# A change to a kernel

A Trainium2 kernel in raw Bass. Each change is traced through the code before it is run; then its result is given, and at the end why.

## The inputs

From the reference program:

~~~python
D_MODEL = 1024
BATCH = 1
SEQ = 2048
DEPTH = 1
DEC_BATCH = 1
DEC_SEQ = 64
PAST_LEN = 512
CHUNK = 64
EPS = 1e-6
GLA_HEADS = 4
GLA_DK = 64
GLA_DV = 128
GLA_KW = GLA_HEADS * GLA_DK
GLA_VW = GLA_HEADS * GLA_DV
GLA_RANK = 16
GLA_TAU = 16.0
POOL_WINDOWS = (2, 4, 8, 16)
POOL_GROUPS = 4
POOL_GW = 128
POOL_W = POOL_GROUPS * POOL_GW
POOL_BUF = 15
GDN_HEADS = 4
GDN_DK = 128
GDN_DV = 128
GDN_KW = GDN_HEADS * GDN_DK
GDN_VW = GDN_HEADS * GDN_DV
CONV_W = 4
GDN_CONV_CH = 2 * GDN_KW + GDN_VW
N_BRANCH = 3
SPLIT_SIZES = (GLA_KW, GLA_KW, GLA_VW, GLA_RANK, GLA_VW,
               POOL_W, POOL_W,
               GDN_CONV_CH, GDN_HEADS, GDN_HEADS, GDN_VW,
               N_BRANCH * D_MODEL)
D_IN = sum(SPLIT_SIZES)
kernel_name = 'hybrid_gla_pool_gdn_stream_step'
_drawn_inputs = setup_inputs
def setup_inputs(seed: int = 0) -> dict:
    key = jax.random.key(seed)
    ks = jax.random.split(key, 24)
    f32 = jnp.float32
    def nrm(k, shape, scale):
        return jax.random.normal(k, shape, f32) * scale
    dt = jnp.exp(jax.random.uniform(ks[21], (DEPTH, GDN_HEADS), f32, math.log(1e-3), math.log(1e-1)))
    return {
        'x_prompt': nrm(ks[0], (BATCH, SEQ, D_MODEL), 1.0),
        'x_sample': nrm(ks[1], (DEC_BATCH, DEC_SEQ, D_MODEL), 1.0),
        'state_gla': nrm(ks[2], (DEPTH, DEC_BATCH, GLA_HEADS, GLA_DK, GLA_DV), 0.3),
        'state_gdn': nrm(ks[3], (DEPTH, DEC_BATCH, GDN_HEADS, GDN_DK, GDN_DV), 0.1),
        'cache_gdn_conv': nrm(ks[4], (DEPTH, DEC_BATCH, CONV_W - 1, GDN_CONV_CH), 1.0),
        'cache_pool': nrm(ks[5], (DEPTH, DEC_BATCH, POOL_BUF, POOL_W), 1.0),
        'norm_pre': 1.0 + nrm(ks[6], (DEPTH, D_MODEL), 0.05),
        'w_in': nrm(ks[7], (DEPTH, D_MODEL, D_IN), D_MODEL ** -0.5),
        'gla_wf2': nrm(ks[8], (DEPTH, GLA_RANK, GLA_KW), GLA_RANK ** -0.5),
        'gla_bf': nrm(ks[9], (DEPTH, GLA_KW), 0.1),
        'gla_norm': 1.0 + nrm(ks[10], (DEPTH, GLA_VW), 0.05),
        'gla_wo': nrm(ks[11], (DEPTH, GLA_VW, D_MODEL), GLA_VW ** -0.5),
        'pool_w': nrm(ks[12], (DEPTH, POOL_GROUPS, POOL_GW, POOL_GW), POOL_GW ** -0.5),
        'pool_scale': 1.0 + nrm(ks[13], (DEPTH, POOL_W), 0.1),
        'pool_wo': nrm(ks[14], (DEPTH, POOL_W, D_MODEL), POOL_W ** -0.5),
        'gdn_conv': nrm(ks[15], (DEPTH, CONV_W, GDN_CONV_CH), CONV_W ** -0.5),
        'gdn_a_log': jnp.log(jax.random.uniform(ks[16], (DEPTH, GDN_HEADS), f32, 1.0, 16.0)),
        'gdn_dt_bias': dt + jnp.log(-jnp.expm1(-dt)),
        'gdn_norm': 1.0 + nrm(ks[17], (DEPTH, GDN_VW), 0.05),
        'gdn_wo': nrm(ks[18], (DEPTH, GDN_VW, D_MODEL), GDN_VW ** -0.5),
        'w_out': nrm(ks[19], (DEPTH, D_MODEL, D_MODEL), D_MODEL ** -0.5),
        'norm_post': 1.0 + nrm(ks[20], (DEPTH, D_MODEL), 0.05),
    }
def setup_inputs(seed=0):
    import zlib
    import numpy as np
    out = dict(_drawn_inputs(seed))
    spreads = {}
    factors = {}
    for name, (base, spread) in spreads.items():
        noise = np.random.default_rng([zlib.crc32(name.encode()), seed]).standard_normal(out[name].shape)
        drawn = base * np.exp(spread * noise) if base else spread * noise
        out[name] = jnp.asarray(drawn.astype(out[name].dtype))
    for name, factor in factors.items():
        out[name] = (out[name] * factor).astype(out[name].dtype)
    return out
~~~

## The kernel

This version passes the check below. Parts that the changes do not touch are left out, as marked.

~~~python
from contextlib import ExitStack
import concourse.bass as bass
from concourse import mybir
F32 = mybir.dt.float32
F32R = mybir.dt.float32r
ALU = mybir.AluOpType
ACT = mybir.ActivationFunctionType
P = 128
DM = 1024
KD = DM // P
NP_ = 2048
NS_ = 64
NT = NP_ + NS_
TILES = 6
TW = NT // TILES
HEADS = 4
CHUNKS = NP_ // P
# ... lines 18 to 20 left out
LEVELS = 7
# ... lines 22 to 40 left out
LATE_GATES = CHUNKS
HALF_TOKENS = NT // 2
EARLY_GATES = 24 - LATE_GATES
F_LATE = F_GATE + EARLY_GATES
# ... lines 45 to 48 left out
A_GATE = A_CONV + 12
# ... lines 50 to 93 left out
    def load(self, sp, d, c, p, n=P):
        feat = d["feat"]
        sp.dma_start(self.inputs[:, p, :, 0:n], feat[:, R_GLA_K:R_END, bass.ds(c * P, n)]).then_inc(self.landed[p], 16)
        for half in range(2):
            rows = slice(HALF * half, HALF * half + HALF)
            sp.dma_start(self.q_pad[rows, p, half::2, 0:n],
                         feat[rows, R_GLA_Q:R_GLA_Q + 2, bass.ds(c * P, n)]).then_inc(self.landed[p], 16)
# ... lines 101 to 105 left out
        self.hi = sb("w_hi", [P, 2, KD, P], F32R)
        self.lo = sb("w_lo", [P, 2, KD, P], F32R)
# ... lines 108 to 111 left out
        self.split_ready = held.add(nc.alloc_semaphore("w_split"))
    def load(self, sp, d, f, p):
        sp.dma_start(self.raw[:, p], d["w_in"][bass.ds(f, 1)].rearrange("a p n -> p (a n)")) \
            .then_inc(self.landed[p], 16)
    def split(self, nc, pool, i, f, p):
        pool.wait_ge(self.landed[p], i * 16 + 16)
        raw = self.raw[:, p].rearrange("p (k m) -> p k m", k=KD)
        zeros = self.zero[:, 0:1].rearrange("p (a b) -> p a b", b=1).to_broadcast([P, KD, P])
        nc.gpsimd.tensor_tensor(self.hi[:, p], raw, zeros, ALU.add).then_inc(self.high_ready, 1)
        pool.wait_ge(self.high_ready, f + 1)
        nc.gpsimd.tensor_tensor(self.lo[:, p], raw, self.hi[:, p].bitcast(F32),
                                ALU.subtract).then_inc(self.split_ready, 1)
# ... lines 124 to 131 left out
        first = max(start, middle)
# ... lines 133 to 139 left out
        now = []
# ... lines 141 to 144 left out
def project_phase(nc, d, hi, lo, consts, weights, first):
    with ExitStack() as ctx, Held(nc) as held:
        def sb(name, shape, dt=F32):
            return ctx.enter_context(nc.sbuf_tensor(name, shape, dt))
        def sem(name):
            return held.add(nc.alloc_semaphore(name))
        w_hi, w_lo = weights.hi, weights.lo
# ... lines 152 to 156 left out
        Y = sb("row_y", [P, 2, ROW])
# ... lines 158 to 172 left out
        dense = ctx.enter_context(nc.psum_tensor("dense", [P, 2, 512], F32))
# ... lines 174 to 191 left out
        w_split = weights.split_ready
        dense_ready = sem("dense_ready")
        act_free = sem("act_free")
# ... lines 195 to 221 left out
        gate_stored = [sem("gate_stored0"), sem("gate_stored1")]
        feat, gates, outs = d["feat"], d["gates"], d["branch_out"]
        PARAMS = 12 * 16
        with nc.Block() as block:
            @block.gpsimd
            def _(pool):
                nc.gpsimd.memset(weights.zero[:, :], 0.0).then_inc(weights.zero_set, 1)
                pool.wait_ge(weights.zero_set, 1)
                for f in range(2):
                    weights.split(nc, pool, 0, f, f)
                for p in range(2):
                    pool.wait_ge(dense_ready, 2 * TILES - 1 + p)
                    weights.split(nc, pool, 1, 2 + p, p)
                with pool.Fori(2, F_LATE // 2) as i:
                    for p in range(2):
                        pool.wait_ge(dense_ready, i * (2 * TILES) + (p - 1) * TILES)
# ... lines 238 to 245 stand in the diff
                    pe.wait_ge(w_split, f + 1)
                    for t in range(TILES):
                        if ahead_of_tile is not None:
# ... lines 249 to 254 left out
                        for k in range(KD):
                            cols = slice(t % 3 * TW, (t % 3 + 1) * TW)
# ... lines 257 to 266 left out
                def forget_gates(b):
                    for t in range(TILES):
                        n = b * TILES + t
                        at_least(pe, side_free, n - 1)
                        nc.tensor.matmul(side[:, n % 2, 0:TW], wf2[:, b * P:(b + 1) * P],
                                         X[0:16, 0, t * TW:(t + 1) * TW], start=True, stop=True) \
                            .then_inc(side_ready, 1)
# ... lines 274 to 353 left out
                with pe.Fori(1, 3) as i:
                    conv_project(i * 2 + 2, 1, square_sums(i * 2))
# ... lines 356 to 364 stand in the diff
                    for t in range(TILES):
                        act.wait_ge(dense_ready, f * TILES + (t + 1))
                        write(t, dense[:, t % 2, 0:TW])
# ... lines 368 to 523 left out
                def gate_block(i, f, p, between=None):
                    def write(t, tile):
                        nc.scalar.copy(Y[:, p, t * TW:(t + 1) * TW], tile).then_inc(act_free, 1)
# ... lines 527 to 533 left out
# ... lines 534 to 543 stand in the diff
# ... lines 544 to 551 left out
                def low(t):
                    dve.wait_ge(hi_ready, t + 1)
                    for half, cols, own in norm_pieces(t):
                        last = nc.vector.tensor_tensor(lo[half][:, :, cols], turned[:, t % 2, :, own],
# ... lines 556 to 618 left out
                def step(ins):
                    steps[0] += 1
                    ins.then_inc(pool_step, 1)
                    dve.wait_ge(pool_step, steps[0])
# ... lines 623 to 739 left out
            def _(sp):
# ... lines 741 to 769 left out
                def load_next(f, p):
                    sp.wait_ge(w_split, f + 1)
                    weights.load(sp, d, f + 2, p)
                def store(dst, row, ready, count, stored):
                    sp.wait_ge(ready, count)
                    sp.dma_start(dst, row).then_inc(stored, 16)
# ... lines 776 to 824 left out
                with sp.Fori(0, EARLY_GATES // 2 - 2) as i:
                    for p in (1, 0):
                        load_next(i * 2 + (F_GATE + 3 - p), p)
                        sp.wait_ge(act_free, i * (2 * TILES) + (A_GATE + 2 - p) * TILES)
                        sp.dma_start(gates[:, bass.ds(i * 2 + (1 - p), 1)].rearrange("p a n -> p (a n)"),
# ... lines 830 to 850 stand in the diff
    with ExitStack() as ctx, Held(nc) as held:
        def sb(name, shape, dt=F32):
            return ctx.enter_context(nc.sbuf_tensor(name, shape, dt))
        def bank(name, shape=(P, HEADS, P)):
            return ctx.enter_context(nc.psum_tensor(name, list(shape), F32))
# ... lines 856 to 875 left out
        state = sb("state", [P, HEADS, P])
        f_last = sb("f_last", [P, 2, 2])
        F = sb("F", [P, LEVELS + 2, 2, P])
# ... lines 879 to 885 left out
        gla_state = sb("gla_state", [P, HEADS, P])
# ... lines 887 to 891 left out
        out_sb = [sb("out_gdn", [P, HEADS, P]), sb("out_gla", [P, HEADS, P])]
# ... lines 893 to 914 left out
        z_ready = held.add(nc.alloc_semaphore("z_ready"))
        z_taken = held.add(nc.alloc_semaphore("z_taken"))
        xt_products = held.add(nc.alloc_semaphore("xt_products"))
        xt_updated = held.add(nc.alloc_semaphore("xt_updated"))
        x_turned = held.add(nc.alloc_semaphore("x_turned"))
        x_taken = held.add(nc.alloc_semaphore("x_taken"))
        pairs_ready = held.add(nc.alloc_semaphore("pairs_ready"))
        pairs_masked = held.add(nc.alloc_semaphore("pairs_masked"))
        att_added = held.add(nc.alloc_semaphore("att_added"))
        h_landed = [held.add(nc.alloc_semaphore(f"h_landed{t}")) for t in range(3)]
        h_good = [held.add(nc.alloc_semaphore(f"h_good{t}")) for t in range(3)]
        gate_w_split = weights.split_ready
        def slot(r):
            return (F_LATE + r) % 2
        gate_ready = held.add(nc.alloc_semaphore("gate_ready"))
        gate_taken = held.add(nc.alloc_semaphore("gate_taken"))
        gate_stored = [held.add(nc.alloc_semaphore(f"late_gate_stored{p}")) for p in range(2)]
# ... lines 932 to 934 left out
        state_landed = held.add(nc.alloc_semaphore("state_landed"))
        state_stored = held.add(nc.alloc_semaphore("state_stored"))
        state_zero = held.add(nc.alloc_semaphore("state_zero"))
        out_stored = held.add(nc.alloc_semaphore("out_stored"))
        outg_stored = held.add(nc.alloc_semaphore("outg_stored"))
        feat, outs, gates = d["feat"], d["branch_out"], d["gates"]
        def now(eng, name, c):
            eng.wait_ge(S[name], c + (2 if name in EARLY else 1))
        def before(eng, name, c):
            assert name in EARLY, name
            eng.wait_ge(S[name], c + 1)
        def preload(eng, names):
            for name in names:
                if name in EARLY:
                    eng.sem_inc(S[name], 1)
        def half_of(h):
            return slice(64 * (h % 2), 64 * (h % 2) + 64)
        def levels_of(n):
            return n.bit_length() - 1
        with nc.Block() as block:
            @block.sync
            def _(sp):
                def load_rows(c, p, n=P):
                    g = feat[AT_G:AT_G + HEADS, R_GB, bass.ds(c * P, n)]
                    sp.dma_start(g_row[:, p, :, 0:n], g.rearrange("(a h) t -> a h t", a=1)
                                 .to_broadcast([P, HEADS, n])).then_inc(row_landed[p], 16)
                def load(c, p, n=P):
                    first.load(sp, d, c, p, n)
                    load_rows(c, p, n)
                def load_h(t):
                    cols = slice(t * TW, (t + 1) * TW)
                    for part, h in enumerate((h_hi, h_lo)):
# ... lines 967 to 976 stand in the diff
                        if swap and r == 1:
# ... lines 978 to 1065 stand in the diff
                def decay_turn(c, i, p, n):
                    pe.wait_ge(in_landed[p], i * 48 + 48)
                    transpose(ring[0][0:n, 2], inputs[:, p, R_GB - R_GLA_K, 0:n], ident).then_inc(S["gbt"], 1)
                def chunk(this, then):
# ... lines 1070 to 1084 stand in the diff
                            w = gate_w_lo if part == 2 else gate_w_hi
                            h = h_lo if part == 1 else h_hi
                            mm = matmul(gate_bank[:, T % 2, 0:TW], w[:, slot(r), k], h[:, k, t * TW:(t + 1) * TW],
# ... lines 1088 to 1123 left out
                    def state_read():
                        now(pe, "QK_taken", c)
                        now(pe, "k_dec_ready", c)
# ... lines 1127 to 1132 stand in the diff
                    def pairs(g):
# ... lines 1134 to 1155 left out
                    for l in range(1, L):
                        s = 1 << l
                        gate_products(3)
                        if l == 1:
                            now(pe, "m0t_taken", c)
                        else:
                            pe.wait_ge(xt_updated, c * (LEVELS - 1) + (l - 1))
                        for h in range(HEADS):
                            mm = matmul(halves_packed(z_bank[0:n, h:h + 1, 0:n // 2], s)[:, 0], M[0:n, h, 0:n],
                                        second_halves(XT[0:n, h:h + 1, 0:n], s)[:, 0], start=True, stop=True)
                        mm.then_inc(z_ready, 1)
                        if l > 1:
                            for h in range(HEADS):
                                mm = transpose(x_bank[0:n, h, 0:n], XT[0:n, h, 0:n], ident[0:n, 0:n])
                            mm.then_inc(x_turned, 1)
# ... lines 1171 to 1177 stand in the diff
                            state_read()
                        pe.wait_ge(z_taken, c * (LEVELS - 1) + l)
                        if l > 1:
                            pe.wait_ge(x_taken, c * TURNS + (l - 1))
                        else:
                            now(pe, "X_ready", c)
                        for h in range(HEADS):
                            mm = matmul(halves_packed(xt_bank[0:n, h:h + 1, 0:n // 2], s)[:, 0], X[0:n, h, 0:n],
# ... lines 1186 to 1191 stand in the diff
                    now(pe, "U0_ready", c)
                    pe.wait_ge(xt_updated, c * (LEVELS - 1) + (L - 1))
                    for h in range(HEADS):
                        mm = matmul(ring[2][0:n, h], XT[0:n, h, 0:n], U[0:n, h], start=True, stop=True)
                    mm.then_inc(S["U"], 1)
                    gate_products(1)
# ... lines 1198 to 1200 left out
                    for h in range(HEADS):
                        matmul(ring[1][0:n, h], gla_att[0:n, h, 0:n], gla_v[0:n, h], start=True, stop=False)
                        mm = matmul(ring[1][0:n, h], q_state[:, h, 0:n], gla_state[:, h], start=False, stop=True)
                    mm.then_inc(S["Og"], 1)
                    gate_products(1)
# ... lines 1206 to 1212 stand in the diff
                        mm = matmul(ring[0][0:n, h], q_dec[:, h, 0:n], state[:, h], start=False, stop=True)
# ... lines 1214 to 1229 left out
                    gate_products(2)
                    now(pe, "dS_taken", c)
                    for h in range(HEADS):
# ... lines 1233 to 1242 stand in the diff
                copy, activation = nc.scalar.copy, nc.scalar.activation
                def head_norm(c, n, which, name, done):
# ... lines 1245 to 1251 left out
                        .then_inc(S[name + "_logs"], 1)
# ... lines 1253 to 1260 stand in the diff
                def decay_rows(c, i, p, n):
# ... lines 1262 to 1279 left out
                def forget_gates(c, i, p, n):
                    now(act, "F_diffs", c)
                    activation(F[:, :, :, 0:n], F[:, :, :, 0:n], ACT.Exp, scale=1.0 / 16).then_inc(S["F_ready"], 1)
                def chunk(this, then):
                    c, i, p, n = this
                    L = levels_of(n)
                    now(act, "vt", c)
                    before(act, "R_taken", c)
                    copy(v_tok[0:n], ring[1][0:n]).then_inc(S["vt_taken"], 1)
                    now(act, "vtg", c)
                    before(act, "dSg", c)
                    copy(gla_v[0:n], ring[0][0:n]).then_inc(S["vtg_taken"], 1)
                    gates_out(c, 0)
                    gates_out(c, 1)
# ... lines 1294 to 1311 stand in the diff
                    copy(U[0:n], ring[2][0:n]).then_inc(S["U_taken"], 1)
# ... lines 1313 to 1316 left out
                    gates_out(c, 4)
                    gates_out(c, 5)
                use_log_exp_tables(nc)
                act.wait_ge(eps_ready, 1)
# ... lines 1321 to 1333 stand in the diff
                    q = q_pad[:, p, :, 0:n]
                    for l in range(levels_of(n)):
                        for b in range(2):
                            f = second_halves(F[:, l + 1, b:b + 1, 0:n], 1 << l)
                            tt(halves_packed(QF[:, l, 2 * b:2 * b + 2, 0:n // 2], 1 << l),
                               second_halves(q[:, 2 * b:2 * b + 2], 1 << l),
                               f.to_broadcast([P, 2] + list(f.shape[2:])), ALU.mult)
                    before(pool, "Og", c)
                    for b in range(2):
                        last = tt(q_state[:, 2 * b:2 * b + 2, 0:n], q[:, 2 * b:2 * b + 2],
                                  F[:, 0, b:b + 1, 0:n].to_broadcast([P, 2, n]), ALU.mult)
                    last.then_inc(S["QF_ready"], 1)
# ... lines 1346 to 1352 stand in the diff
                       upper[0:n, 0:n].rearrange("p (a b) -> p a b", a=1).to_broadcast([n, HEADS, n]),
# ... lines 1354 to 1365 left out
                    L = levels_of(n)
                    for l in range(L):
                        s = 1 << l
                        own = second_halves(gla_att[0:n, :, 0:n], s)
                        ins = tt(own, own, halves_packed(masked[0:n, :, l, 0:n // 2], s), ALU.add)
                        if l < L - 1:
                            ins.then_inc(att_added, 1)
                            pool.wait_ge(att_added, c * (LEVELS - 1) + (l + 1))
                        else:
                            ins.then_inc(S["gla_att_ready"], 1)
                    if then is not None:
                        queries(*then)
                    if gates:
                        pool.wait_ge(gate_ready, c * TILES + TILES)
                        split_gate_w(c + 1, 1)
# ... lines 1381 to 1388 stand in the diff
                tt, stt, cp = nc.vector.tensor_tensor, nc.vector.scalar_tensor_tensor, nc.vector.tensor_copy
                def gate_sums(c, i, p, n):
                    dve.wait_ge(in_landed[p], i * 48 + 48)
                    before(dve, "QF_ready", c)
                    before(dve, "KF_ready", c)
                    for b in range(2):
                        last = nc.vector.tensor_tensor_scan(F[:, 0, b, 0:n], ones[:, 0:n],
                                                            inputs[:, p, R_LOGF - R_GLA_K + b, 0:n],
                                                            0.0, ALU.mult, ALU.add)
                    last.then_inc(S["b_ready"], 1)
                def decay_columns(c, i, p, n):
                    now(dve, "gbt", c)
                    cp(decay_beta[0:n, p], ring[0][0:n, 2].rearrange("p (a b) -> p a b", b=32)[:, 1:3, 0:HEADS]) \
                        .then_inc(S["gb_taken"], 1)
                    dve.wait_ge(row_landed[p], i * 16 + 16)
                    now(dve, "gb_taken", c)
                    before(dve, "kt_taken", c)
                    tt(d_col[0:n], g_row[0:n, p, :, n - 1], decay_beta[0:n, p, 0], ALU.subtract) \
                        .then_inc(S["dcol_diff"], 1)
                def gate_diffs(c, i, p, n, levels):
# ... lines 1409 to 1422 left out
                def keys(c, i, p, n):
                    now(dve, "F_ready", c)
                    before(dve, "kdtg", c)
                    cp(f_last[:, p], F[:, 0, :, n - 1])
                    for b in range(2):
# ... lines 1428 to 1434 stand in the diff
                    def over_heads(x, m=HEADS):
# ... lines 1436 to 1453 left out
                       ALU.subtract).then_inc(S["m0t_taken"], 1)
# ... lines 1455 to 1461 stand in the diff
                        now(dve, "att_masked", c)
# ... lines 1463 to 1468 left out
                    def take_pairs(g):
                        b, first, last = g // 2, LEVEL_GROUPS[g % 2].start, min(LEVEL_GROUPS[g % 2].stop, L)
                        dve.wait_ge(pairs_ready, c * HEADS + g + 1)
                        tt(masked[0:n, 2 * b:2 * b + 2, first:last, 0:n // 2].rearrange("p h l t -> p l h t"),
                           pair_bank[0:n, 0:last - first, 0:n].rearrange("p l (h t) -> p l h t", h=2),
                           level_masks[0:n, first:last, 0:n // 2].rearrange("p l (a t) -> p l a t", a=1)
                           .to_broadcast([n, last - first, 2, n // 2]), ALU.mult).then_inc(pairs_masked, 1)
                    ahead = {4: range(0, 4), 5: range(4, LEVELS)}
                    for l in range(1, L):
                        s = 1 << l
                        dve.wait_ge(z_ready, c * (LEVELS - 1) + l)
                        level = level_masks[0:n, l:l + 1, 0:n // 2].to_broadcast([n, HEADS, n // 2])
                        tt(halves_packed(Z[0:n, :, 0:n // 2], s), halves_packed(z_bank[0:n, :, 0:n // 2], s),
                           halves_packed(level, s), ALU.mult).then_inc(z_taken, 1)
                        if l == 1:
# ... lines 1484 to 1486 left out
                        elif l <= HEADS + 1:
                            take_pairs(l - 2)
                        else:
                            values()
                        dve.wait_ge(xt_products, c * (LEVELS - 1) + l)
                        new = second_halves(XT[0:n, :, 0:n], s)
                        tt(new, new, halves_packed(xt_bank[0:n, :, 0:n // 2], s),
                           ALU.subtract).then_inc(xt_updated, 1)
                        if l == 1:
# ... lines 1496 to 1514 left out
                    def gate_outputs(name, which, z, done):
                        now(dve, name, c)
                        dve.wait_ge(out_stored if which == 0 else outg_stored, c * 16 + 16)
# ... lines 1518 to 1524 left out
                    last.then_inc(S["dS_taken"], 1)
# ... lines 1526 to 1530 left out
                    last.then_inc(S["dSg_taken"], 1)
# ... lines 1532 to 1549 stand in the diff
    THEN = 4
    def __init__(self, nc, held, offset):
        def at(name, shape):
# ... lines 1553 to 1583 left out
        for half in range(2):
# ... lines 1585 to 1591 left out
def closing_phase(nc, d, late):
    K = 12
    LAST = TILES_B - 1
    with ExitStack() as ctx, Held(nc) as held:
        def sb(name, shape, dt=F32):
            return ctx.enter_context(nc.sbuf_tensor(name, shape, dt))
        def sem(name):
            return held.add(nc.alloc_semaphore(name))
# ... lines 1600 to 1614 left out
        ROW = 4 * DM
        w_hi = over("wout_hi", hi_at, [P, KD, DM], F32R)
        w_lo = over("wout_lo", lo_at, [P, KD, DM], F32R)
# ... lines 1618 to 1637 left out
        w_high, w_split = sem("wout_high"), sem("wout_split")
# ... lines 1639 to 1686 left out
                def store(t, p, n=P):
                    y_out = d["y_prompt"][bass.ds(t * P, P), :] if n == P else d["y_sample"]
                    sp.wait_ge(result_ready, t + 1)
                    sp.dma_start(y_out, result[0:n, p]).then_inc(stored[p], 16)
# ... lines 1691 to 2079 left out
~~~

## The check

Each version is built for the chip and then run in the instruction-level simulator with its race detector on. The run must end, and the outputs must be finite and agree with the reference within bounds. A version can fail by a data race, a semaphore race, a deadlock, NaN or inf, wrong values, a read of memory that it has not written, or a refusal by the build. The simulator fills memory that was never written with NaN and refuses most reads of bytes that still belong to an earlier tile. The race detector takes semaphore waits and drains, with what follows from them, as order. Queue order serves between TensorE's matmuls and transposes, except in the row-tile case below; on another engine it does not order a compute instruction's write after an earlier compute instruction's read, whatever the distance. It also counts as data races, when nothing orders them, two engines on one PSUM bank and 32-partition quadrant, reads included; two matmuls from different row tiles of one tiling mode into one bank and quadrant; and two Pool instructions in which different Q7 cores both read or both write the same 16 partitions, the cores being counted from each operand's start partition. A wait on an engine's compute instruction covers its earlier compute instructions. Most reads of SBUF or PSUM bytes last written under another tensor's name are refused, padding included.

## Change 1, to the kernel above

~~~diff
--- before.py
+++ after.py
@@ -238,8 +238,6 @@
                         weights.split(nc, pool, i, i * 2 + p, p)
                 pool.wait_ge(dense_ready, (F_LATE - 2) * TILES)
                 weights.split(nc, pool, F_LATE // 2, F_LATE - 1, 0)
-                pool.wait_ge(dense_ready, (F_LATE - 1) * TILES)
-                weights.split(nc, pool, F_LATE // 2, F_LATE, 1)
             @block.tensor
             def _(pe):
                 def project(f, p, own, before, ahead_of_tile=None):
@@ -356,9 +354,21 @@
                     conv_project(i * 2 + 3, 0, square_sums(i * 2 + 1))
                 conv_project(8, 1, square_sums(6))
                 conv_project(9, 0, square_sums(7))
-                with pe.Fori(0, 1 + EARLY_GATES // 2) as i:
+                with pe.Fori(0, EARLY_GATES // 2) as i:
                     conv_project(i * 2 + 10, 1)
                     conv_project(i * 2 + 11, 0)
+                for n in range(TILES):
+                    u, t = n // 3, n % 3
+                    if t == 0:
+                        pe.wait_ge(w_split, F_LATE - 1 + u)
+                    pe.wait_ge(act_free, (A_GATE + EARLY_GATES - 2) * TILES + n - 1)
+                    out = dense[:, n % 2, 0:TW]
+                    for k in range(KD):
+                        cols = slice(t * TW, (t + 1) * TW)
+                        nc.tensor.matmul(out, w_hi[:, 1 - u, k], hi[1][:, k, cols], start=(k == 0), stop=False)
+                        nc.tensor.matmul(out, w_hi[:, 1 - u, k], lo[1][:, k, cols], start=False, stop=False)
+                        mm = nc.tensor.matmul(out, w_lo[:, 1 - u, k], hi[1][:, k, cols], start=False, stop=(k == KD - 1))
+                    mm.then_inc(dense_ready, 1)
             @block.scalar
             def _(act):
                 def tiles(f, write):
@@ -534,10 +544,16 @@
                 gate_block(0, F_GATE, 1, between=last_sigmoid)
                 act.wait_ge(qkv_stored[0], 6 * 16)
                 gate_block(0, F_GATE + 1, 0)
-                with act.Fori(1, EARLY_GATES // 2) as i:
+                with act.Fori(1, EARLY_GATES // 2 - 1) as i:
                     for p in (1, 0):
                         act.wait_ge(gate_stored[p], i * 16)
                         gate_block(i, i * 2 + (F_GATE + 1 - p), p)
+                for n in range(TILES):
+                    p, t = 1 - n // 3, 3 + n % 3
+                    if t == 3:
+                        act.wait_ge(gate_stored[p], (EARLY_GATES // 2 - 1) * 16)
+                    act.wait_ge(dense_ready, (F_LATE - 2) * TILES + n + 1)
+                    nc.scalar.copy(Y[:, p, t * TW:(t + 1) * TW], dense[:, n % 2, 0:TW]).then_inc(act_free, 1)
             @block.vector
             def _(dve):
                 nc.vector.memset(eps[:, :], EPS).then_inc(eps_set, 1)
@@ -830,21 +846,20 @@
                                      Y[:, p, 0:NT]).then_inc(gate_stored[p], 16)
                 for p in range(2):
                     sp.wait_ge(qkv_stored[p], 6 * 16)
-                for c in range(2):
-                    first.load(sp, d, c, c)
-                for n in range(EARLY_GATES - 4, EARLY_GATES - 1):
+                first.load(sp, d, CHUNKS, 0, NS_)
+                first.load(sp, d, 0, 1)
+                for n in range(EARLY_GATES - 4, EARLY_GATES - 2):
                     p = 1 - n % 2
                     store(gates[:, n], Y[:, p, 0:NT], act_free, (A_GATE + n + 1) * TILES, gate_stored[p])
-                    if n < EARLY_GATES - 2:
-                        load_next(F_LATE - 2 + n - (EARLY_GATES - 4), 1 - (n - (EARLY_GATES - 4)))
-                n = EARLY_GATES - 1
-                for t in range(0, TILES, 2):
-                    at = slice(t * TW, (t + 2) * TW)
-                    store(gates[:, n, at], Y[:, 0, at], act_free, (A_GATE + n) * TILES + t + 2, gate_stored[0])
+                    load_next(F_LATE - 2 + n - (EARLY_GATES - 4), 1 - (n - (EARLY_GATES - 4)))
+                for n, tiles, p in ((0, (3, 6), 1), (1, (3, 5), 0), (1, (5, 6), 0)):
+                    at = slice(tiles[0] * TW, tiles[1] * TW)
+                    store(gates[:, EARLY_GATES - 2 + n, at], Y[:, p, at], act_free,
+                          (A_GATE + EARLY_GATES - 2) * TILES + n * 3 + tiles[1] - 3, gate_stored[p])
                 sp.wait_ge(caches_stored, 4 * 16)
                 sp.wait_ge(h_saved, 2 * 16)
                 sp.wait_ge(gate_stored[1], EARLY_GATES // 2 * 16)
-                sp.wait_ge(gate_stored[0], (EARLY_GATES // 2 + TILES // 2 - 1) * 16)
+                sp.wait_ge(gate_stored[0], (EARLY_GATES // 2 + 1) * 16)
 def chunk_phase(nc, d, consts, h_hi, h_lo, late, weights, first):
     TURNS = LEVELS - 2
     LEVEL_GROUPS = (range(0, 4), range(4, LEVELS))
@@ -967,10 +982,10 @@
                         sp.dma_start(h[:, :, cols].bitcast(F32), d["h_second"][:, part, :, cols]) \
                             .then_inc(h_landed[t], 16)
                 def load_gate_w(c, r, half):
-                    weights.load(sp, d, c * 2 + (F_LATE + r - half * LATE_GATES), slot(r))
+                    weights.load(sp, d, c * 2 + (F_LATE - 2 + r - half * LATE_GATES), slot(r))
                 def gate_traffic(c, half, next_half, swap=False):
                     if next_half is not None:
-                        sp.wait_ge(gate_w_split, c * 2 + (F_LATE + 1))
+                        sp.wait_ge(gate_w_split, c * 2 + (F_LATE - 1))
                         load_gate_w(c + 1, 0, next_half)
                     for T in range(TILES):
                         r, t = T // 3, T % 3
@@ -978,88 +993,82 @@
                             sp.wait_ge(gate_ready, c * TILES + (T + 1))
                             load_h(t)
                         sp.wait_ge(gate_taken, c * TILES + (T + 3))
-                        sp.dma_start(gates[:, bass.ds(c * 2 + (EARLY_GATES + r - half * LATE_GATES), 1),
+                        sp.dma_start(gates[:, bass.ds(c * 2 + (EARLY_GATES - 2 + r - half * LATE_GATES), 1),
                                            half * HALF_TOKENS + t * TW:half * HALF_TOKENS + (t + 1) * TW]
                                      .rearrange("p a n -> p (a n)"), gate_row[:, T % 2]) \
                             .then_inc(gate_stored[T % 2], 16)
                         if T == 0 and next_half is not None:
-                            sp.wait_ge(gate_w_split, c * 2 + (F_LATE + 2))
+                            sp.wait_ge(gate_w_split, c * 2 + F_LATE)
                             load_gate_w(c + 1, 1, next_half)
-                def store(c, n=P):
+                def store(c, tok, n=P):
                     now(sp, "outg_ready", c)
-                    sp.dma_start(outs[:, 0:4, bass.ds(c * P, n)], out_sb[1][:, :, 0:n]).then_inc(outg_stored, 16)
+                    sp.dma_start(outs[:, 0:4, bass.ds(tok * P, n)], out_sb[1][:, :, 0:n]).then_inc(outg_stored, 16)
                     now(sp, "out_ready", c)
-                    sp.dma_start(outs[:, 8:12, bass.ds(c * P, n)], out_sb[0][:, :, 0:n]).then_inc(out_stored, 16)
+                    sp.dma_start(outs[:, 8:12, bass.ds(tok * P, n)], out_sb[0][:, :, 0:n]).then_inc(out_stored, 16)
+                def store_states(c, gdn, gla):
+                    now(sp, "dS_taken", c)
+                    now(sp, "dSg_taken", c)
+                    sp.dma_start(d[gdn].rearrange("h d v -> d h v"), state[:, :, :]).then_inc(state_stored, 16)
+                    for h in range(HEADS):
+                        sp.dma_start(d[gla][h], gla_state[half_of(h), h]).then_inc(state_stored, 16)
                 sp.sem_inc(out_stored, 16)
                 sp.sem_inc(outg_stored, 16)
                 for q in range(2):
                     sp.sem_inc(gate_stored[q], 16)
-                for c in range(2):
-                    load_rows(c, c)
+                load_rows(CHUNKS, 0, NS_)
+                load_rows(0, 1)
                 sp.dma_start(masks[:, :], d["masks"]).then_inc(masks_landed, 16)
                 for t in range(3):
-                    sp.sem_inc(h_good[t], CHUNKS // 2)
-                def outputs(c, p):
-                    store(c)
-                    load(c + 2, p)
+                    sp.sem_inc(h_good[t], CHUNKS // 2 + 1)
+                sp.wait_ge(state_zero, 1)
+                sp.dma_start(state[:, :, :], d["state_gdn"].rearrange("h d v -> d h v")).then_inc(state_landed, 16)
+                for h in range(HEADS):
+                    sp.dma_start(gla_state[half_of(h), h], d["state_gla"][h]).then_inc(state_landed, 16)
+                def outputs(c, tok, p):
+                    store(c, tok)
+                    load(tok + 2, p)
+                gate_traffic(0, 0, None)
+                store_states(0, "new_gdn_sample", "new_gla_sample")
+                store(0, CHUNKS, NS_)
+                load(1, 0)
                 with sp.Fori(0, CHUNKS // 4 - 1) as i:
                     for p in range(2):
-                        gate_traffic(i * 2 + p, 0, 0)
-                        outputs(i * 2 + p, p)
-                gate_traffic(CHUNKS // 2 - 2, 0, 0)
-                outputs(CHUNKS // 2 - 2, 0)
-                gate_traffic(CHUNKS // 2 - 1, 0, 1, swap=True)
+                        gate_traffic(i * 2 + (1 + p), 0, 0)
+                        outputs(i * 2 + (1 + p), i * 2 + p, 1 - p)
+                gate_traffic(CHUNKS // 2 - 1, 0, 0)
+                outputs(CHUNKS // 2 - 1, CHUNKS // 2 - 2, 1)
+                gate_traffic(CHUNKS // 2, 0, 1, swap=True)
                 for t in range(3):
                     if t == 2:
-                        outputs(CHUNKS // 2 - 1, 1)
+                        outputs(CHUNKS // 2, CHUNKS // 2 - 1, 0)
                     sp.wait_ge(h_landed[t], 2 * 16)
                     sp.sem_inc(h_good[t], CHUNKS // 2)
                 with sp.Fori(CHUNKS // 4, CHUNKS // 2 - 1) as i:
                     for p in range(2):
-                        gate_traffic(i * 2 + p, 1, 1)
-                        outputs(i * 2 + p, p)
-                gate_traffic(CHUNKS - 2, 1, 1)
-                store(CHUNKS - 2)
-                load(CHUNKS, 0, NS_)
-                gate_traffic(CHUNKS - 1, 1, None)
-                store(CHUNKS - 1)
-                now(sp, "dS_taken", CHUNKS - 1)
-                now(sp, "dSg_taken", CHUNKS - 1)
-                sp.dma_start(d["new_gdn_prompt"].rearrange("h d v -> d h v"), state[:, :, :]) \
-                    .then_inc(state_stored, 16)
-                for h in range(HEADS):
-                    sp.dma_start(d["new_gla_prompt"][h], gla_state[half_of(h), h]).then_inc(state_stored, 16)
-                sp.wait_ge(state_stored, 5 * 16)
-                sp.dma_start(state[:, :, :], d["state_gdn"].rearrange("h d v -> d h v")).then_inc(state_landed, 16)
-                for h in range(HEADS):
-                    sp.dma_start(gla_state[half_of(h), h], d["state_gla"][h]).then_inc(state_landed, 16)
-                sp.wait_ge(out_stored, 16 * 4)
-                sp.wait_ge(outg_stored, 16 * 4)
+                        gate_traffic(i * 2 + (1 + p), 1, 1)
+                        outputs(i * 2 + (1 + p), i * 2 + p, 1 - p)
+                gate_traffic(CHUNKS - 1, 1, 1)
+                store(CHUNKS - 1, CHUNKS - 2)
+                gate_traffic(CHUNKS, 1, None)
+                sp.wait_ge(out_stored, 16 * 5)
+                sp.wait_ge(outg_stored, 16 * 5)
                 for q in range(2):
-                    sp.wait_ge(gate_stored[q], 16 * (LATE_GATES * TILES // 2 + 1))
+                    sp.wait_ge(gate_stored[q], 16 * ((CHUNKS + 1) * TILES // 2 + 1))
                 late.load_in_chunk_phase(sp, d)
-                store(CHUNKS, NS_)
-                now(sp, "dS_taken", CHUNKS)
-                now(sp, "dSg_taken", CHUNKS)
-                sp.dma_start(d["new_gdn_sample"].rearrange("h d v -> d h v"), state[:, :, :]) \
-                    .then_inc(state_stored, 16)
-                for h in range(HEADS):
-                    sp.dma_start(d["new_gla_sample"][h], gla_state[half_of(h), h]).then_inc(state_stored, 16)
+                store_states(CHUNKS, "new_gdn_prompt", "new_gla_prompt")
+                store(CHUNKS, CHUNKS - 1)
                 sp.wait_ge(state_stored, 10 * 16)
                 sp.wait_ge(out_stored, 16 * (CHUNKS + 2))
                 sp.wait_ge(outg_stored, 16 * (CHUNKS + 2))
-                for q in range(2):
-                    sp.wait_ge(gate_stored[q], 16 * (LATE_GATES * TILES // 2 + 1))
-            def per_chunk(eng, chunk, first_round=0):
-                with eng.Fori(first_round, CHUNKS // 2 - 1) as i:
+            SAMPLE, FIRST, SECOND = (0, 0, 0, NS_), (1, 0, 1, P), (2, 1, 0, P)
+            LAST = (CHUNKS, CHUNKS // 2, 0, P)
+            def per_chunk(eng, chunk):
+                chunk(SAMPLE, FIRST)
+                chunk(FIRST, SECOND)
+                with eng.Fori(1, CHUNKS // 2) as i:
                     chunk((i * 2, i, 0, P), (i * 2 + 1, i, 1, P))
                     chunk((i * 2 + 1, i, 1, P), (i * 2 + 2, i + 1, 0, P))
-                i = CHUNKS // 2 - 1
-                sample = (CHUNKS, i + 1, 0, NS_)
-                chunk((CHUNKS - 2, i, 0, P), (CHUNKS - 1, i, 1, P))
-                chunk((CHUNKS - 1, i, 1, P), sample)
-                chunk(sample, None)
-            FIRST_CHUNK = (0, 0, 0, P)
+                chunk(LAST, None)
             @block.tensor
             def _(pe):
                 matmul, transpose = nc.tensor.matmul, nc.tensor.transpose
@@ -1070,15 +1079,15 @@
                     c, i, p, n = this
                     I = inputs[:, p]
                     L = levels_of(n)
-                    sample = then is None
+                    sample = n == NS_
                     steps = [0]
                     def gate_products(count):
                         count *= 3
-                        for g in range(steps[0], 0 if sample else steps[0] + count):
+                        for g in range(steps[0], steps[0] + count):
                             T, k, part = g // (3 * KD), g // 3 % KD, g % 3
                             r, t = T // 3, T % 3
                             if g % (9 * KD) == 0:
-                                pe.wait_ge(gate_w_split, c * 2 + (F_LATE + r + 1))
+                                pe.wait_ge(gate_w_split, c * 2 + (F_LATE + r - 1))
                             if k == 0 and part == 0:
                                 pe.wait_ge(gate_taken, c * TILES + (T + 1))
                                 pe.wait_ge(h_good[t], c + 1)
@@ -1127,6 +1136,8 @@
                         before(pe, "dS_taken", c)
                         if sample:
                             pe.wait_ge(state_landed, 5 * 16)
+                        elif isinstance(c, int) and c == 1:
+                            pe.wait_ge(state_zero, 2)
                         for h in range(HEADS):
                             mm = matmul(ring[2][0:n, h], k_dec[:, h, 0:n], state[:, h], start=True, stop=True)
                         mm.then_inc(S["R"], 1)
@@ -1171,7 +1182,7 @@
                         between[l]()
                         if l == 1:
                             gate_products(2)
-                        if l == 3 and not sample:
+                        if l == 3 and then is not None:
                             now(pe, "diag_taken", c)
                             decay_turn(*then)
                         if l == LEVELS - 1:
@@ -1186,6 +1197,7 @@
                                         halves_packed(Z[0:n, h:h + 1, 0:n // 2], s)[:, 0], start=True, stop=True)
                         mm.then_inc(xt_products, 1)
                     if L < LEVELS:
+                        gate_products(3)
                         key_turns()
                         state_read()
                     gate_products(3)
@@ -1206,7 +1218,7 @@
                     now(pe, "kdtg_taken", c)
                     now(pe, "q_dec_ready", c)
                     now(pe, "U_taken", c)
-                    if not sample:
+                    if then is not None:
                         now(pe, "gb_taken", then[0])
                     for h in range(HEADS):
                         matmul(ring[0][0:n, h], att[0:n, h, 0:n], U[0:n, h], start=True, stop=False)
@@ -1233,10 +1245,10 @@
                         mm = transpose(ring[1][:, h, 0:n], sq[1][0:n, h], ident[0:n, 0:n])
                     mm.then_inc(S["OgT"], 1)
                     gate_products(2)
-                    assert sample or steps[0] == 6 * 3 * KD
+                    assert steps[0] == 6 * 3 * KD
                 pe.wait_ge(pad_set, 1)
                 preload(pe, PE_)
-                decay_turn(*FIRST_CHUNK)
+                decay_turn(*SAMPLE)
                 per_chunk(pe, chunk)
             @block.scalar
             def _(act):
@@ -1253,8 +1265,6 @@
                     now(act, name + "_logs", c)
                     activation(rstd[0:n, which], logs[0:n, which], ACT.Exp, scale=-0.5).then_inc(S[done], 1)
                 def gates_out(c, t):
-                    if isinstance(c, int) and c == CHUNKS:
-                        return
                     act.wait_ge(gate_ready, c * TILES + (t + 1))
                     act.wait_ge(gate_stored[t % 2], c * (TILES // 2 * 16) + (t // 2 + 1) * 16)
                     copy(gate_row[:, t % 2], gate_bank[:, t % 2, 0:TW]).then_inc(gate_taken, 1)
@@ -1294,18 +1304,19 @@
                     for l in range(2, L):
                         act.wait_ge(x_turned, c * TURNS + (l - 1))
                         copy(X[0:n, :, 0:n], x_bank[0:n, :, 0:n]).then_inc(x_taken, 1)
+                        if l in (4, 5):
+                            gates_out(c, l - 2)
                         if then is not None:
                             if l == 2:
                                 decay_rows(*then)
                             elif l == 3:
                                 decay_diffs(*then)
                             elif l == 4:
-                                gates_out(c, 2)
                                 decay_matrix(*then)
-                            elif l == 5:
-                                gates_out(c, 3)
                             elif l == 6:
                                 forget_gates(*then)
+                    if L < LEVELS:
+                        forget_gates(*then)
                     now(act, "kdtg", c)
                     copy(gla_k[0:n], ring[0][0:n, 0:2]).then_inc(S["kdtg_taken"], 1)
                     now(act, "U", c)
@@ -1321,13 +1332,13 @@
                 preload(act, ACT_)
                 act.sem_inc(gate_taken, 2)
                 for step in (decay_rows, decay_diffs, decay_matrix, forget_gates):
-                    step(*FIRST_CHUNK)
+                    step(*SAMPLE)
                 per_chunk(act, chunk)
             @block.gpsimd
             def _(pool):
                 tt = nc.gpsimd.tensor_tensor
                 def split_gate_w(c, r):
-                    weights.split(nc, pool, c + (F_LATE + r) // 2, c * 2 + (F_LATE + r), slot(r))
+                    weights.split(nc, pool, c + (F_LATE + r) // 2 - 1, c * 2 + (F_LATE - 2 + r), slot(r))
                 def queries(c, i, p, n):
                     now(pool, "F_ready", c)
                     before(pool, "kdtg", c)
@@ -1346,7 +1357,7 @@
                 def chunk(this, then):
                     c, i, p, n = this
                     I = inputs[:, p]
-                    gates = then is not None and then[3] == P
+                    gates = then is not None
                     now(pool, "dec_ready", c)
                     before(pool, "O", c)
                     tt(att[0:n, :, 0:n], dec[0:n, :, 0:n],
@@ -1381,8 +1392,7 @@
                 preload(pool, POOL_)
                 pool.wait_ge(pad_set, 1)
                 pool.wait_ge(masks_landed, 16)
-                split_gate_w(0, 1)
-                queries(*FIRST_CHUNK)
+                queries(*SAMPLE)
                 per_chunk(pool, chunk)
             @block.vector
             def _(dve):
@@ -1428,7 +1438,11 @@
                         k = inputs[:, p, b:b + 1, 0:n].to_broadcast([P, LEVELS + 1, n])
                         last = tt(KF[:, :, b, 0:n], k, F[:, 1:LEVELS + 2, b, 0:n], ALU.mult)
                     last.then_inc(S["KF_ready"], 1)
-                def chunk(this, then, opening=False):
+                def zero_states():
+                    dve.wait_ge(state_stored, 5 * 16)
+                    nc.vector.memset(state[:, :, :], 0.0)
+                    nc.vector.memset(gla_state[:, :, :], 0.0).then_inc(state_zero, 1)
+                def chunk(this, then):
                     c, i, p, n = this
                     I = inputs[:, p]
                     L = levels_of(n)
@@ -1455,7 +1469,9 @@
                     now(dve, "M0_ready", c)
                     tt(X[0:n, :, 0:n], over_heads(ident[0:n, 0:n]), X[0:n, :, 0:n],
                        ALU.subtract).then_inc(S["X_ready"], 1)
-                    if opening:
+                    if isinstance(c, int) and c == 1:
+                        zero_states()
+                    if n == NS_:
                         keys(*this)
                     def queries_keys():
                         now(dve, "QK", c)
@@ -1532,18 +1548,16 @@
                     gate_outputs("OT", 0, R_GDN_Z, "out_ready")
                     gate_outputs("OgT", 1, R_GLA_Z, "outg_ready")
                 nc.vector.memset(eps[:, :], EPS).then_inc(eps_ready, 1)
-                nc.vector.memset(state[:, :, :], 0.0)
+                nc.vector.memset(F[:, LEVELS, :, 0:NS_], 0.0)
                 nc.vector.memset(gla_state[:, :, :], 0.0).then_inc(state_zero, 1)
                 dve.wait_ge(state_zero, 1)
                 preload(dve, DVE_)
                 dve.sem_inc(pairs_masked, 1)
-                decay_columns(*FIRST_CHUNK)
-                gate_sums(*FIRST_CHUNK)
-                gate_diffs(*FIRST_CHUNK, range(LEVELS))
+                decay_columns(*SAMPLE)
+                gate_sums(*SAMPLE)
+                gate_diffs(*SAMPLE, range(LEVELS))
                 dve.wait_ge(masks_landed, 16)
-                chunk(FIRST_CHUNK, (1, 0, 1, P), opening=True)
-                chunk((1, 0, 1, P), (2, 1, 0, P))
-                per_chunk(dve, chunk, 1)
+                per_chunk(dve, chunk)
 class LateWeights:
     BYTES = 4
     FIRST = 3
~~~

### Trace

1. Hunks in order.
 - Pool phase 1: drops the split of `F_LATE` (w slot 1, `w_split`).
 - PE phase 1: gate loop cut to 4 trips; six new tiles from `hi[1]`, `lo[1]` into `dense`, with `act_free`, `dense_ready`.
 - ACT phase 1: loop to 3; six half-row copies to `Y`, `gate_stored`.
 - SP phase 1: sample goes to input slot 0, chunk 0 to slot 1; half-row stores.
 - SP chunk phase: gate indices shifted by 2, `store_states`, sample first, prompt chunk t becomes round t+1, `state_landed`, `h_good`.
 - `per_chunk`: order SAMPLE (c=0, n=64), FIRST, loop, LAST.
 - PE chunk: `sample = n == NS_`, extra `gate_products(3)`, `state_zero` wait.
 - ACT: `gates_out` always, `forget_gates` after a short loop.
 - Pool: `split_gate_w` counts, `gates`, starts with `queries(*SAMPLE)`.
 - DVE: `zero_states`, F memset, `keys` inside the sample's chunk, unified `per_chunk`.

2. Weight slots in phase 1. `split(F_LATE // 2, F_LATE - 1, 0)` puts an even index in slot 0, so F_LATE is odd, and F_LATE-2 sits in slot 1. PE reads `w_hi[:, 1 - u]`: u=0 gives slot 1, u=1 gives slot 0, with waits `w_split` >= F_LATE-1 and F_LATE. These are f+1 for each index. Neither slot is overwritten in this phase after the removed split. Closed.

3. Dense banks. Six gates leave `act_free` at (A_GATE+6)*6. Tile n writes bank n%2 and waits for that plus n-1, hence for tile n-2 to be copied. ACT waits `dense_ready` (F_LATE-2)*6+n+1. Tile 0 needs the first new increment, tile 5 the sixth. Closed.

4. Y slots. ACT waits `gate_stored[p]` >= 48 before half rows 3..5. Slot 1 stored gates 0, 2, 4 and slot 0 stored 1, 3, 5, so 48 each. Stores wait base+3, base+5, base+6, matching tiles (3,6), (3,5), (5,6). Final totals are 4 and 5 stores; the waits ask `EARLY_GATES // 2` = 4 and 4+1 = 5. Closed.

5. Late gates. Rounds 0..8 write first halves of gates 6..23. Rounds 9..16 write `2c+6+r-16` = 8..23, second halves. Gates 6 and 7, second half, came from phase 1. Full cover. Round 16 loads index 32+F_LATE-2-16+r = F_LATE+14+r, gates 22 and 23. Closed.

6. Split counters. Phase 1 preloads raw F_LATE and F_LATE+1 through `load_next`. Pool `split_gate_w(1, r)` uses f = F_LATE+r and i = 1+(F_LATE+r)//2-1 = f//2, agreeing with `landed[p] >= i*16+16`. SP in round 1 waits `w_split` >= F_LATE+1 before refilling slot 1. Closed.

7. Inputs. Sample in slot 0, i=0; chunk 0 in slot 1, i=0; `load(1, 0)` makes slot 0 i=1. Round 1 calls `outputs(1, 0, 1)`, loading chunk 2 into slot 1 with i=1. Round 8 loads chunk 9 into slot 0; round 14 loads chunk 15 into slot 0, and LAST is (16, 8, 0). Third `in_landed` unit matches 48 per load. `h_good` starts at 9 for c+1 up to 9, then 17 for c=16. Closed.

8. State. DVE zeroes `gla_state`, sets `state_zero`; SP then loads all of `state` and the halves of `gla_state`. PE waits `state_landed` 80. `zero_states` waits `state_stored` 80, and PE in round 1 waits `state_zero` 2. The memsets wait for the DMAs' full counts. `F[:, LEVELS, :, 0:NS_]` is set to 0 so the Exp and the `KF` product over level 6 of the sample read written bytes. Closed.

9. PE gate steps for the sample. The level loop has one trip fewer, hence three fewer units, and the new `gate_products(3)` under `if L < LEVELS` restores them. The assertion on 144 steps can hold; the contents of `between` are left out.

10. Question: do the per-level semaphores still match when the short chunk is first? `levels_of(64)` = 6 and `levels_of(128)` = 7 = LEVELS. On Pool, the loop `for l in range(L)` does `ins.then_inc(att_added, 1)` only for l < L-1. In the sample, l = 0..4 gives 5 increments, and the waits `c * (LEVELS - 1) + (l + 1)` with c=0 ask 1..5, all met. Sample ends with `att_added` = 5.
 Round 1, n=128: l=0 increments to 6, then `pool.wait_ge(att_added, 1 * 6 + 1)` asks 7. The only visible incrementer is Pool itself, and its next increment is behind this wait.
 In the old order, 16 full chunks made 96 increments, and the sample at c=16 waited 97..101. There the short chunk was last, so nothing depended on its missing sixth increment.

11. Is there a compensating increment? The lines after the Pool loop are printed up to `split_gate_w(c+1, 1)` and the preload section. None touches `att_added`. The diff adds none. The left-out lines are unchanged.

12. The same test on other engines. PE increments `z_ready` at l=1..5 in the sample, so 5. In round 1, PE at l=1 raises it to 6, while DVE runs `dve.wait_ge(z_ready, c * (LEVELS - 1) + l)` with 6+1 = 7. PE next does `pe.wait_ge(z_taken, c * (LEVELS - 1) + l)` = 7, while `z_taken` is 5. PE waits for DVE and DVE waits for PE: a closed cycle. `xt_products` and `xt_updated` have the same shortage. `x_turned` gets l=2..5 = 4 against `TURNS` = 5, so ACT in round 1 would ask 6 with 5 available. The printed loop bodies hold no correction.

13. Does anything stop the run earlier? In round 0 all multiples of c are zero, so the level waits are met. ACT's `forget_gates(*FIRST)` after the l loop needs `F_diffs` for round 1; the `ahead` keys 4 and 5 lie inside the sample's l=1..5, though the lines calling it are left out. The sample's state stores follow `dS_taken`. No race shows in the printed accesses.

14. Weighing. The gate arithmetic, slots, state reload and phase 1 tail close. The level semaphores do not: the sample delivers one increment too few for each, and round 1 waits for a number never reached, on every schedule. PE and DVE stop against `z_taken` and `z_ready` at level 1 of the first prompt chunk, with Pool stopping on `att_added`. The forecast is a hang.

Verdict before the run: it deadlocks (chance of passing: 4 in 100).

### Result

The version deadlocked.

~~~text
DeadlockException: Deadlock detected!
simulate(): machine quiescent with 9 timeline(s) still parked — deadlock:
  Core 0: PE waits for DVE, DVE waits for PE.
  The program has branches, so an instruction said to be still to come may never run.
  Core 0: PE is stuck at I-8325 (EventSemaphore, just before kernel.py:1196): z_taken (Sem173) is 5 and must be >= 7. DVE I-10746 (TensorTensor, kernel.py:1497) would add 1, but DVE is stuck at it; 23 more instructions would add to it.
  Core 0: DVE is stuck at I-10746 (TensorTensor, kernel.py:1497): z_ready (Sem172) is 6 and must be >= 7. PE I-8343 (Matmult, kernel.py:1175) would add 1, but comes 17 instructions after I-8325, where PE is stuck; 22 more instructions would add to it.
  Core 0: SP is stuck at I-13361 (FusedRegOps, just before kernel.py:996): gate_taken (Sem188) is 10 and must be >= 11. ACT I-9896 (TensorCopy, kernel.py:1270) would add 1, but comes 12 instructions after I-9877, where ACT is stuck; 21 more instructions would add to it.
  Core 0: PL is stuck at I-10325 (EventSemaphore, just before kernel.py:120): gate_ready (Sem187) is 8 and must be >= 9. PE I-8363 (Matmult, kernel.py:1096) would add 1, but comes 34 instructions after I-8325, where PE is stuck; 21 more instructions would add to it.
  Core 0: ACT is stuck at I-9877 (TensorCopy, kernel.py:1306): x_turned (S
~~~

## Trying a fix

Steps 10 and 12 found this fault. `z_taken` at 5 against 7 and `z_ready` at 6 against 7 are step 12's pair; ACT's cut line begins with `x_turned`. The repair must supply the sample's missing increment on all seven level semaphores, including `att_added`.

~~~diff
--- before.py
+++ after.py
@@ -1204,4 +1204,7 @@
                     now(pe, "U0_ready", c)
                     pe.wait_ge(xt_updated, c * (LEVELS - 1) + (L - 1))
+                    if L < LEVELS:
+                        for level_sem in (z_ready, z_taken, xt_products, xt_updated, x_turned, x_taken):
+                            pe.sem_inc(level_sem, 1)
                     for h in range(HEADS):
                         mm = matmul(ring[2][0:n, h], XT[0:n, h, 0:n], U[0:n, h], start=True, stop=True)
@@ -1385,4 +1388,6 @@
                         else:
                             ins.then_inc(S["gla_att_ready"], 1)
+                    if L < LEVELS:
+                        pool.sem_inc(att_added, 1)
                     if then is not None:
                         queries(*then)
~~~

The sample now leaves six counts on `z_ready`, `z_taken`, `xt_products`, `xt_updated` and `att_added`, and five on `x_turned` and `x_taken`, so round 1 finds its bases. PE adds its six after waiting for `xt_updated` at 5 and `x_taken` at 4, hence after the increments that the sample's waits count. Pool adds after its own wait for 5. The main risk is a second fault in rounds 1 to 16, which never ran to the end, notably the late weight load during a full chunk. Chance of passing: 66 in 100.

The patched version passed the check.

The pass confirms that restoring the missing counts clears the hang and that no second fault follows in the simulator; the patched version was not run on a chip. It cures the count, adds no wait, and keeps the sample first. Neither hunk was tested alone, so the need for each added increment rests on the code. PE now adds to three semaphores that DVE or ACT otherwise raises, `z_taken`, `xt_updated` and `x_taken`.

## Why change 1 failed

A wait for a value that no reachable increment supplies never ends, so a wait with a fixed stride per round, its base left unchanged, needs the rounds before it to deliver a full stride each, or added increments that make up the difference. That follows from the code's arithmetic. Before the change the short sample was last, and no later round used its total. A chip would hang too; the Trainium skill's page on debugging hangs lists an unsatisfiable set of semaphore waits among the causes.

The trace in hindsight. The forecast of a hang was right, and step 12 decided it. Step 10 found the same shortage on `att_added`, which the patched version also corrects.

Step 14 is false in "Pool stopping on `att_added`": Pool stopped earlier, at `gate_ready` 8, needing 9. The 5 in step 12's "ask 6 with 5 available" counts a turn of round 1 that PE never reached; at the stop `x_turned` is 4, by the code. Step 5's "Round 16 loads" is false: `gate_traffic(CHUNKS - 1, 1, 1)`, which is round 15, loads those weights, and round 16 passes `None`.

Steps 9, 11 and 13 leaned partly on left-out lines. The pass of the patched version settles the doubts of steps 9 and 13 for the simulator. The stop before Pool's `att_added` wait and the joint test of both hunks leave step 11 resting on the printed code.

To carry over. When a shorter iteration is moved from last to a place before full ones, recount each semaphore whose wait uses a fixed stride per iteration against the increments the short one really makes, starting with the next full iteration's first wait.
